# A change to a kernel

A Trainium2 kernel in raw Bass. Each change is traced through the code before it is run; then its result is given, and at the end why.

## The inputs

From the reference program:

~~~python
D_MODEL = 1024
BATCH = 1
SEQ = 2048
DEPTH = 2
EPS = 1e-6
GLA_HEADS = 4
GLA_DK = 64
GLA_DV = 128
GLA_GATE_RANK = 16
GLA_TAU = 16.0
GLA_CHUNK = 64
GLA_WIDTH = GLA_HEADS * GLA_DV
MLA_HEADS = 4
MLA_Q_RANK = 256
MLA_KV_RANK = 128
MLA_NOPE = 128
MLA_ROPE = 64
MLA_V = 128
MLA_QBLOCK = 128
MLA_WIDTH = MLA_HEADS * MLA_V
ROPE_THETA = 10000.0
SG_GROUPS = 8
SG_WIDTH = 2 * D_MODEL
SG_CHUNK = 128
N_EVEN = (DEPTH + 1) // 2
N_ODD = DEPTH // 2
EVEN_SPLITS = (GLA_HEADS * GLA_DK, GLA_HEADS * GLA_DK, GLA_WIDTH, GLA_GATE_RANK, GLA_GATE_RANK, GLA_WIDTH,
               MLA_Q_RANK, MLA_KV_RANK, MLA_ROPE, MLA_WIDTH)
EVEN_IN = sum(EVEN_SPLITS)
ODD_IN = 3 * SG_WIDTH
kernel_name = "hybrid_gla_mla_gmlp_encoder"
_drawn_inputs = setup_inputs
def setup_inputs(seed: int = 0) -> dict:
    key = jax.random.key(seed)
    ks = jax.random.split(key, 32)
    nrm = lambda k, shape, s: jax.random.normal(k, shape, jnp.float32) * s
    gain = lambda k, shape: 1.0 + nrm(k, shape, 0.02)
    D = D_MODEL
    x = nrm(ks[0], (BATCH, SEQ, D), 1.0)
    c = nrm(ks[1], (BATCH, D), 1.0)
    positions = jnp.arange(SEQ, dtype=jnp.int32)[None, :] + jax.random.randint(ks[2], (BATCH, 1), 0, 1024, jnp.int32)
    return {
        "x": x,
        "c": c,
        "positions": positions,
        "w_mod": nrm(ks[3], (DEPTH, D, 3 * D), 0.5 * D ** -0.5),
        "b_mod": nrm(ks[4], (DEPTH, 3 * D), 0.1),
        "g_pre": gain(ks[5], (DEPTH, D)),
        "g_post": gain(ks[6], (DEPTH, D)),
        "w_in_e": nrm(ks[7], (N_EVEN, D, EVEN_IN), D ** -0.5),
        "gla_w_gate_f": nrm(ks[8], (N_EVEN, GLA_GATE_RANK, GLA_HEADS * GLA_DK), GLA_GATE_RANK ** -0.5),
        "gla_b_gate_f": nrm(ks[9], (N_EVEN, GLA_HEADS * GLA_DK), 0.5),
        "gla_w_gate_b": nrm(ks[10], (N_EVEN, GLA_GATE_RANK, GLA_HEADS * GLA_DK), GLA_GATE_RANK ** -0.5),
        "gla_b_gate_b": nrm(ks[11], (N_EVEN, GLA_HEADS * GLA_DK), 0.5),
        "gla_g_norm": gain(ks[12], (N_EVEN, GLA_DV)),
        "mla_g_q": gain(ks[13], (N_EVEN, MLA_Q_RANK)),
        "mla_w_uq": nrm(ks[14], (N_EVEN, MLA_Q_RANK, MLA_HEADS * (MLA_NOPE + MLA_ROPE)), MLA_Q_RANK ** -0.5),
        "mla_g_kv": gain(ks[15], (N_EVEN, MLA_KV_RANK)),
        "mla_w_ukv": nrm(ks[16], (N_EVEN, MLA_KV_RANK, MLA_HEADS * (MLA_NOPE + MLA_V)), MLA_KV_RANK ** -0.5),
        "w_out_e": nrm(ks[17], (N_EVEN, GLA_WIDTH + MLA_WIDTH, D), (GLA_WIDTH + MLA_WIDTH) ** -0.5),
        "w_in_o": nrm(ks[18], (N_ODD, D, ODD_IN), D ** -0.5),
        "sg_g_norm": gain(ks[19], (N_ODD, SG_WIDTH)),
        "sg_b_norm": nrm(ks[20], (N_ODD, SG_WIDTH), 0.02),
        "sg_w_s": nrm(ks[21], (N_ODD, SG_GROUPS, SG_CHUNK, SG_CHUNK), SG_CHUNK ** -0.5),
        "sg_b_s": 1.0 + nrm(ks[22], (N_ODD, SG_GROUPS, SG_CHUNK), 0.1),
        "w_out_o": nrm(ks[23], (N_ODD, SG_WIDTH, D), SG_WIDTH ** -0.5),
    }
def setup_inputs(seed=0):
    import zlib
    import numpy as np
    out = dict(_drawn_inputs(seed))
    spreads = {}
    factors = {'g_pre': 3.381,
     'g_post': 6.079,
     'gla_g_norm': 8.0,
     'mla_g_q': 8.0,
     'mla_g_kv': 8.0,
     'sg_g_norm': 8.0,
     'sg_b_norm': 8.0,
     'sg_b_s': 2.708}
    for name, (base, spread) in spreads.items():
        noise = np.random.default_rng([zlib.crc32(name.encode()), seed]).standard_normal(out[name].shape)
        drawn = base * np.exp(spread * noise) if base else spread * noise
        out[name] = __import__('jax').numpy.asarray(drawn.astype(out[name].dtype))
    for name, factor in factors.items():
        out[name] = (out[name] * factor).astype(out[name].dtype)
    return out
~~~

## The kernel

This version passes the check below. Parts that the changes do not touch are left out, as marked.

~~~python
from contextlib import ExitStack
import numpy as np
import concourse.bass as bass
from concourse import mybir
F32 = mybir.dt.float32
F32R = mybir.dt.float32r
I32 = mybir.dt.int32
ALU = mybir.AluOpType
ACT = mybir.ActivationFunctionType
AX = mybir.AxisListType.X
ds = bass.ds
P = 128
D = 1024
S = 2048
KD = D // P
NT = S // P
# ... lines 17 to 20 left out
MH, NOPE, ROPE, MV = 4, 128, 64, 128
QR, KVR = 256, 128
SGW = 2048
# ... lines 24 to 32 left out
O_RKR = 2 * RANK
# ... lines 34 to 39 left out
def emit(nc, a, out):
# ... lines 41 to 46 left out
    x1 = scratch("x1", (S, D))
    gla_vs = scratch("gla_vs", (NT, P, GH * DV + 2 * DV))
    gla_a = scratch("gla_a", (NT, P, GH, P))
    sg_v = scratch("sg_v", (S, SGW))
    sgT = scratch("sgT", (CT, P, S))
    with ExitStack() as ctx:
        def sem(name):
            return ctx.enter_context(nc.semaphore(name))
        def at(name, off, shape, dt=F32):
            return nc.alloc_sbuf_tensor_at(name, shape, dt, offset=off)
        K = 1024
        base = (nc.sbuf_base + 63) // 64 * 64
        ident = at("ident", base, [P, P])
        ones = at("ones", base + 512, [P, P])
        mod_a = at("mod_a", base + 1024, [P, 2, KD])
        mod_b = at("mod_b", base + 1088, [P, 2, KD])
        cvec = at("cvec", base + 1152, [P, KD])
        gpre = at("gpre", base + 1184, [P, 2, KD])
        small = at("small", base + 1248, [P, 80])
        gate = at("gate", base + 1568, [P, 2, D])
        negh = at("negh", base + 1568 + 8 * K, [P, 16])
        zero = at("zero", base + 1632 + 8 * K, [P, 8])
        eps = small[:, 52:53]
        H0 = base + 1664 + 8 * K
        hTh = at("hTh", H0, [P, KD, S], F32R)
        hTl = at("hTl", H0 + 64 * K, [P, KD, S], F32R)
        X0 = H0 + 128 * K
        macc0 = at("macc0", X0, [P, 2 * D])
        mw0 = at("mw0", X0 + 8 * K, [P, 4, D])
        whi0 = at("whi0", X0, [P, 2, KD, P], F32R)
        wlo0 = at("wlo0", X0 + 8 * K, [P, 2, KD, P], F32R)
        wraw0 = at("wraw0", X0 + 16 * K, [P, 2, D])
        xt = at("xt", X0 + 24 * K, [P, 2, 4, D])
# ... lines 80 to 85 stand in the diff
        W0, W1 = (wraw0, whi0, wlo0), (wraw1, whi1, wlo1)
        PS = ctx.enter_context(nc.psum_tensor("PS", [P, 8, 512], F32))
# ... lines 88 to 90 left out
        def const_load(sp):
            sp.dma_start(cvec[:, :], a["cvec"]).then_inc(s_const, 16)
            sp.dma_start(ident[:, :], a["cst"][:, C_ID:C_ID + P]).then_inc(s_const, 16)
# ... lines 94 to 107 left out
        s_mod = sem("s_mod")
        def mod_rows(sp):
            for l in range(2):
                sp.dma_start(gate[:, l, :], a["gpost"][l:l + 1, :].broadcast_to([P, D])).then_inc(s_gp, 16)
            sp.wait_ge(s_mz, 1)
            sp.dma_start(macc0[0:1, :], a["bmod"][0:1, 0:2 * D]).then_inc(s_gp, 16)
        def mod_load(sp, n):
# ... lines 115 to 117 left out
            sp.dma_start(mw0[:, n % 4, :], a["wmod"][0, k * P:(k + 1) * P, half * D:(half + 1) * D]).then_inc(s_mw[n % 4], 16)
# ... lines 119 to 137 left out
        def mod_end(dve, l):
            dve.wait_ge(s_mps, l + 1)
            dve.scalar_tensor_tensor(mod_a[:, l, :], PS[:, 0, KD:2 * KD], 1.0, gpre[:, l, :], ALU.add, ALU.mult
                                     ).then_inc(s_mod, 1)
            dve.tensor_copy(mod_b[:, l, :], PS[:, 0, 0:KD]).then_inc(s_mod, 1)
        s_x = [sem("s_x0"), sem("s_x1")]
        s_sq = sem("s_sq")
        s_rs = sem("s_rs")
        s_xn = sem("s_xn")
# ... lines 147 to 162 stand in the diff
        def norm_act_front(act, g):
            act.wait_ge(s_x[g % 2], 16 * (g // 2 + 1))
            for t in range(4):
                n = 4 * g + t
# ... lines 167 to 178 stand in the diff
                act.wait_ge(s_mod, 2 * l + 2)
            if k % 2 == 0:
# ... lines 181 to 193 stand in the diff
            pool.wait_ge(s_sq, 4 * (g + 1))
            pool.tensor_scalar(small[:, r], small[:, c], 1.0 / D, EPS, ALU.mult, ALU.add).then_inc(s_rs, 1)
            pool.wait_ge(s_rs, 2 * g + 1)
            pool.tensor_tensor(small[:, r], small[:, r], negh[:, 0:4], ALU.pow).then_inc(s_rs, 1)
        def norm_pool_scale(pool, g):
            pool.wait_ge(s_rs, 2 * g + 2)
            if g:
                pool.wait_ge(s_tp, 8 * g)
# ... lines 202 to 207 stand in the diff
                k = (m + 1) % 8
                dve.wait_ge(s_tp, m + 2)
                if m % 32 == 0:
# ... lines 211 to 223 stand in the diff
            if k == 0:
# ... lines 225 to 235 stand in the diff
        s_wlo = sem("s_wlo")
        s_pb = sem("s_pb")
        s_pev = sem("s_pev")
        s_pst = [sem("s_pst0"), sem("s_pst1")]
        def tile_load(sp, name, g, i, s, w):
            sp.wait_ge(s_wlo, g + 1)
            sp.dma_start(w[0][:, s, :], a[name][ds(2 * i + s, 1), :, :].rearrange("a p f -> p (a f)")
                         ).then_inc(s_wr[s], 16)
        def tile_split(pool, g, h, s, w):
# ... lines 245 to 247 left out
            pool.wait_ge(s_pb, 16 if isinstance(g, int) and g == 2 else 4 * g + 4)
            pool.tensor_tensor(hi, w[0][:, s, :], zero[:, 0:1].broadcast_to([P, D]), ALU.add).then_inc(s_whi, 1)
            pool.wait_ge(s_whi, g + 1)
            pool.tensor_tensor(lo, w[0][:, s, :], hi.bitcast(F32), ALU.subtract).then_inc(s_wlo, 1)
        def tile_block(pe, s, tb, bank, w):
            b = slice(tb * 512, (tb + 1) * 512)
# ... lines 254 to 270 left out
        def proj_evict(act, j):
# ... lines 272 to 275 left out
            act.activation(pev[:, j % 2, :], PS[:, j % 2, :], ACT.Silu if g >= T_GZ else ACT.Copy).then_inc(s_pev, 1)
        def proj_block(pe, j):
# ... lines 278 to 280 left out
            if j < 8:
                pe.wait_ge(s_hl, 8 * (tb + 1))
# ... lines 283 to 368 left out
        def gates_load(sp):
            sp.wait_ge(s_tp, 32)
            sp.wait_ge(s_hl, 32)
            for dst, src in ((gw2[:, :], a["w2"]), (gb2[:, :], a["b2"]), (ggn[:, :], a["gnorm"]),
                             (gmask[:, :], a["cst"][:, C_MASK:C_INVF])):
                sp.dma_start(dst, src).then_inc(s_gc, 16)
# ... lines 375 to 391 left out
        def gates_act(act, i):
# ... lines 393 to 395 left out
            for u in range(2):
                act.wait_ge(s_gl, 2 * i + u + 1)
                act.activation(gt1[:, u, :], PS[:, 2 + 2 * (i % 2) + u, :], ACT.Abs, bias=gb2[:, n:n + 1]).then_inc(s_ga, 1)
# ... lines 399 to 401 left out
            act.activation(gt1[:, :, :], gt1[:, :, :], ACT.Ln, bias=1.0).then_inc(s_ga, 2)
        def gates_dve_start(dve):
            dve.wait_ge(s_tp, 32)
            dve.wait_ge(s_hl, 32)
# ... lines 406 to 410 left out
        def gates_dve(dve, i):
# ... lines 412 to 420 left out
            dve.tensor_tensor(gt2[:, :, :], gt2[:, :, :], gt1[:, :, :], ALU.subtract).then_inc(s_gmin, 2)
# ... lines 422 to 463 left out
        def level_fe(sp, t, p):
            s, tok = t % 2 * 2 + p, slice(t * P, (t + 1) * P)
# ... lines 466 to 472 left out
            sp.dma_start(l_fe[:, o + 2 * P:o + 3 * P], cumT[p, :, tok]).then_inc(s_ll[s], 16)
        def level_kq(sp, t, p):
            s, tok = t % 2 * 2 + p, slice(t * P, (t + 1) * P)
# ... lines 476 to 515 left out
        def level_pe(pe, y):
# ... lines 517 to 521 left out
            pe.sem_inc(s_mlb, 1)
# ... lines 523 to 868 left out
        def rope_keys(sp):
            for dst, r in ((kr32, 0), (krs, 1)):
                for half in range(4):
                    src = O_RKR + ROPE // 2 * ((half + r) % 2)
# ... lines 873 to 1041 left out
        def lat_pe(pe, t, part):
# ... lines 1043 to 1045 left out
            for n in LAT_USES[ph][part]:
# ... lines 1047 to 1057 left out
                if n == 0:
                    pe.wait_ge(s_psq, 2 * tb + 2)
                    for u in range(4):
                        tok = slice(u * P, (u + 1) * P)
# ... lines 1062 to 1086 left out
        def main_sp(sp):
            def load(t):
                s, tok = t % 4, slice(t * P, (t + 1) * P)
                if t >= 4:
                    sp.wait_ge(s_mo, t - 3)
                    sp.wait_ge(s_mc, t - 3)
                sp.dma_start(m_fe[:, s].rearrange("p d h c -> p (d h) c"), cumT[0:4, :, tok].rearrange("n p c -> p n c")
                             ).then_inc(s_ml[s], 16)
                sp.dma_start(m_kq[:, s].rearrange("p h w c -> p (h w) c"), projT[T_GK:T_GK + 4, :, tok].rearrange("n p c -> p n c")
                             ).then_inc(s_ml[s], 16)
                sp.dma_start(m_vs[:, s, :], gla_vs[t, :, :]).then_inc(s_ml[s], 16)
                sp.wait_ge(s_las[0], 16 * (t + 1))
                sp.wait_ge(s_las[1], 16 * (t + 1))
                sp.dma_start(attT[:, s, :, :], gla_a[t, :, :, :]).then_inc(s_ml[s], 16)
# ... lines 1101 to 1105 left out
            def store(t):
                sp.wait_ge(s_mgz, t + 1)
                sp.dma_start(mixT[0:GH, :, t * P:(t + 1) * P].rearrange("h p c -> p h c"), og[:, t % 2, :, :]
                             ).then_inc(s_mst[t % 2], 16)
# ... lines 1110 to 1336 left out
        def piece_pe(pe, h, n, bank):
# ... lines 1338 to 1343 left out
            else:
                for t in range(4):
                    tok, o = slice((4 * n - 16 + t) * P, (4 * n - 15 + t) * P), PS[:, bank, t * P:(t + 1) * P]
# ... lines 1347 to 1393 left out
        def mod1_load(sp, h, i, u):
            l, c = (0, 2 * D + u * 512) if h == MH - 1 else (1, (2 * h + u) * 512)
            sp.wait_ge(s_macc, i * 2 + (h * NT + u + 2 * KD - 1))
            sp.dma_start(mw1[:, u, :], a["wmod"][l:l + 1, ds(i * P, P), c:c + 512].rearrange("a p f -> (a p) f")).then_inc(s_mw[u], 16)
        def mod1_sum(dve, h, i, u):
# ... lines 1399 to 1403 left out
            dve.scalar_tensor_tensor(acc, mw1[:, u, :], cvec[:, ds(i, 1)], acc, ALU.mult, ALU.add).then_inc(s_macc, 1)
# ... lines 1405 to 1411 left out
        def mod1_end(dve):
            mod_end(dve, 1)
            for bank, m, j in ((1, 1, 0), (2, 1, 1), (3, 0, 0), (4, 0, 1)):
                g = gate[:, m, j * 512:(j + 1) * 512]
                dve.tensor_tensor(g, PS[:, bank, :], g, ALU.mult).then_inc(s_mod, 1)
        def attn_pe(pe):
# ... lines 1418 to 1443 left out
            def values(h, I, c):
# ... lines 1445 to 1448 left out
                for k in range(4 * c, 4 * c + 4):
                    o, tok = PS[:, 6, 0:2 * P], slice(k * P, (k + 1) * P)
# ... lines 1451 to 1454 left out
            def step(h, i, fill):
                I = i + h * NP_
                first = isinstance(i, int) and i == 0
                for u in range(2):
                    N = i * 2 + (h * NT + u)
                    turned = not (h == 0 and first and u == 0)
                    before = not (h == 0 and first)
# ... lines 1462 to 1513 left out
        def attn_act(act):
            def exps(N, i, u, b):
# ... lines 1516 to 1518 left out
                act.activation(pb_[:, u, blk(b)], PS[:, b, :], ACT.Exp, bias=nm[:, u:u + 1],
                               scale=rq2[:, 0, ds(i * 2 + u, 1)], accum_out=rs4[:, u, b:b + 1]).then_inc(s_exp, 1)
            def his(N, J, u, c):
                act.wait_ge(s_T, N * 4 + c + 9)
                act.wait_ge(s_O, J * 4 + (c + 1 if u == 0 else 4))
                act.activation(pth[:, 4 * c:4 * c + 4, u * P:(u + 1) * P], PS[:, 4 + c % 2, :].rearrange("p (k q) -> p k q", k=4),
                               ACT.Copy).then_inc(s_hi, 1)
            def step(h, i, fill):
                I = i + h * NP_
                for u in range(2):
                    N = i * 2 + (h * NT + u)
# ... lines 1530 to 1566 left out
        def attn_dve(dve):
# ... lines 1568 to 1582 left out
            def los(N, u, c):
                dve.wait_ge(s_hi, N * 4 + c + 1)
                o = slice(4 * c, 4 * c + 4), slice(u * P, (u + 1) * P)
                dve.tensor_tensor(ptl[:, o[0], o[1]], PS[:, 4 + c % 2, :].rearrange("p (k q) -> p k q", k=4),
                                  pth[:, o[0], o[1]].bitcast(F32), ALU.subtract).then_inc(s_lo, 1)
# ... lines 1588 to 1596 left out
            def step(h, i, fill):
                I = i + h * NP_
                for u in range(2):
                    N = i * 2 + (h * NT + u)
# ... lines 1601 to 1640 left out
        def attn_pool(pool):
            def split(N, I, u):
                pool.wait_ge(s_qi[u], I * 16 + 16)
                pool.wait_ge(s_S, N * 4 + 4)
                pool.tensor_tensor(qsl[:, u, 0:3:2, :], qraw[:, u, :, :],
                                   zero[:, 0:1].unsqueeze(1).broadcast_to([P, 2, P]), ALU.add).then_inc(s_q, 1)
                pool.wait_ge(s_q, N * 3 + 7)
                pool.tensor_tensor(qsl[:, u, 1, :], qraw[:, u, 0, :], qsl[:, u, 0, :].bitcast(F32), ALU.subtract).then_inc(s_q, 1)
                pool.wait_ge(s_q, N * 3 + 8)
                pool.tensor_tensor(qsl[ROPE:P, u, 2, :], qraw[ROPE:P, u, 1, :], qsl[ROPE:P, u, 2, :].bitcast(F32), ALU.subtract
                                   ).then_inc(s_q, 1)
                pool.wait_ge(s_q, N * 3 + 9)
            def diagonal(N, I, u):
                pool.wait_ge(s_rinv, N * 2 + 2)
                pool.wait_ge(s_rb, I + 1)
                pool.tensor_tensor(diag[:, u, :], ident[:, :], rinv[:, u:u + 1].broadcast_to([P, P]), ALU.mult).then_inc(s_dg, 1)
# ... lines 1657 to 1665 left out
        def attn_sp(sp):
# ... lines 1667 to 1669 left out
            def query(N, u):
                sp.wait_ge(s_q, N * 3 + 3)
                sp.dma_start(qraw[:, u, :, :], q_all[:, :, ds(N * P, P)].rearrange("w p q -> p w q")).then_inc(s_qi[u], 16)
# ... lines 1673 to 1676 left out
            def store(h, i, I):
                sp.wait_ge(s_oe, I + 2)
                sp.dma_start(mixT[h + GH, :, ds(i * (2 * P), 2 * P)], ost[:, :]
                             ).then_inc(s_ast, 16)
            def step(h, i, last):
                I = i + h * NP_
# ... lines 1683 to 1694 left out
            for h in range(MH):
                step(h, 0, False)
                with sp.Fori(1, NP_ - (h == MH - 1)) as i:
                    step(h, i, False)
            step(MH - 1, NP_ - 1, True)
            def last_store():
                store(MH - 1, NP_ - 1, MH * NP_ - 1)
                sp.wait_ge(s_ast, 16 * MH * NP_ + 16)
            return last_store
# ... lines 1704 to 1706 left out
        OX = (H0 + 64 * K, X0)
        OL = (24, 32)
        O_W = [dict(h=at("ow_h%d" % l, H0, [P, OK[l], D], F32R), lo=at("ow_l%d" % l, H0 + OK[l] * 4 * K, [P, OK[l], D], F32R),
                    f=at("of_%d" % l, OX[l], [P, OF[l], OK[l], P]), fh=at("of_h%d" % l, OX[l] + 8 * K, [P, 2, OK[l], P], F32R),
                    fl=at("of_l%d" % l, OX[l] + OL[l] * K, [P, 2, OK[l], P], F32R),
# ... lines 1712 to 1718 stand in the diff
        ossq = small[:, 50:52]
        s_owr = [sem("s_owr0"), sem("s_owr1")]
# ... lines 1721 to 1730 left out
        s_oz = sem("s_oz")
        s_ost = [sem("s_ost0"), sem("s_ost1")]
# ... lines 1733 to 1735 left out
            return (OK[0] + NT - O_G) * l + OK[l] + t - O_G
        def tile_loop(eng, step, last=NT):
# ... lines 1738 to 1744 stand in the diff
            for k in range(2):
                sp.dma_start(o["wr"][:, k, :], w[k]).then_inc(s_owr[k], 16)
            if l == 0:
                sp.wait_ge(s_macc, 2 * KD + MH * NT)
            for k in range(OK[l]):
                c = o_c(l, k)
                if k == 2 and before:
                    before()
# ... lines 1753 to 1759 left out
            def load_f(t, u):
                sp.wait_ge(s_ofl, o_f(l, t) + 1 - OF[l])
                sp.dma_start(o["f"][:, u % OF[l], :, :], feat[:, :, ds(t * P, P)].rearrange("k p c -> p k c")
                             ).then_inc(s_of[u], 16)
            def load_x(t, u):
                sp.wait_ge(s_oz, (NT * l + t) * 2 + 2)
                sp.dma_start(o["x"][:, u, :], res[ds(t * P, P), :]).then_inc(s_ox[u], 16)
            def store(t, u):
                sp.wait_ge(s_oz, (NT * l + t) * 2 + 6)
                sp.dma_start(out[ds(t * P, P), :], o["y"][:, u, :]).then_inc(s_ost[u], 16)
            def step(t, i, u):
                if not isinstance(t, int) or t < NT - 1:
                    load_f(t + 1, 1 - u)
                store(t - 2, u)
                load_x(t, u)
# ... lines 1775 to 1780 stand in the diff
                load_x(t + 2, t % 2)
                if t == 1:
                    load_f(6, 0)
# ... lines 1784 to 1794 stand in the diff
                act.wait_ge(s_owr[c % 2], 32 * (c // 2 + 1))
                act.activation(o["h"][:, k, :], o["wr"][:, c % 2, :], ACT.Copy).then_inc(s_owh, 1)
                if k >= 2:
                    act.wait_ge(s_ok, c - 1)
                act.activation(o["gh"][:, c % 2, :], o["gr"][:, c % 2, :], ACT.Copy).then_inc(s_ofh, 1)
            def split(t, i, u):
                act.wait_ge(s_of[u], (6 * l + i - 1) * 16)
                if isinstance(t, int) and t < O_G + 2:
                    if t == O_G + 1:
                        act.wait_ge(s_ok, o_c(l, OK[l]))
                else:
                    act.wait_ge(s_om, NT * l + t - 1)
                act.activation(o["fh"][:, u, :, :], o["f"][:, u % OF[l], :, :], ACT.Copy).then_inc(s_ofh, 1)
            def squares(t, i, u, bank=None):
                act.wait_ge(s_om, NT * l + t + 1)
                if l or not isinstance(t, int) or t >= 2:
                    act.wait_ge(s_ost[u], (i + NT // 2 * l) * 16)
                b = 4 * u if bank is None else bank
                act.activation(o["y"][:, u, :], PS[:, b:b + 2, :].rearrange("p b f -> p (b f)"), ACT.Square,
                               scale=D ** -0.5, accum_out=ossq[:, u:u + 1]).then_inc(s_osq, 1)
            def step(t, i, u):
                split(t, i, u)
                squares(t - 2, i - 1, u)
            split(4, 2, 0)
            squares(0, 0, 0, 0)
            squares(1, 0, 1, 2)
# ... lines 1821 to 1826 stand in the diff
            squares(NT - 2, NT // 2 - 1, 0)
            squares(NT - 1, NT // 2 - 1, 1)
        def out_pool(pool, l, between=None):
            o = O_W[l]
            for k in range(OK[l]):
                c = o_c(l, k)
                pool.wait_ge(s_ofh, o_f(l, O_G) - OK[l] + k + 1)
                pool.tensor_tensor(o["gl"][:, c % 2, :], o["gr"][:, c % 2, :], o["gh"][:, c % 2, :].bitcast(F32),
                                   ALU.subtract).then_inc(s_ofl, 1)
            def split(t, i, u):
                pool.wait_ge(s_ofh, o_f(l, t) + 1)
                pool.tensor_tensor(o["fl"][:, u, :, :], o["f"][:, u % OF[l], :, :], o["fh"][:, u, :, :].bitcast(F32),
                                   ALU.subtract).then_inc(s_ofl, 1)
            def rstd(t, i, u):
                n = NT * l + t
                pool.wait_ge(s_osq, n + 1)
                pool.tensor_tensor(ors[:, u:u + 1], ossq[:, u:u + 1], eps, ALU.add).then_inc(s_or, 1)
                pool.wait_ge(s_or, n * 2 + 1)
                pool.tensor_tensor(ors[:, u:u + 1], ors[:, u:u + 1], negh[:, 0:1], ALU.pow).then_inc(s_or, 1)
            def step(t, i, u):
                split(t, i, u)
                rstd(t - 2, i - 1, u)
            split(4, 2, 0)
            rstd(0, 0, 0)
            rstd(1, 0, 1)
            split(5, 2, 1)
            rstd(2, 1, 0)
            rstd(3, 1, 1)
            tile_loop(pool, step)
            if between:
# ... lines 1857 to 1863 stand in the diff
                dve.wait_ge(s_owh, c + 1)
                dve.tensor_tensor(o["lo"][:, k, :], o["wr"][:, c % 2, :], o["h"][:, k, :].bitcast(F32), ALU.subtract
                                  ).then_inc(s_owl, 1)
            def tile(t, i, u, bank=None):
                n, b = NT * l + t, 4 * u if bank is None else bank
                dve.wait_ge(s_or, n * 2 + 2)
                dve.scalar_tensor_tensor(o["y"][:, u, :], PS[:, b:b + 2, :].rearrange("p b f -> p (b f)"),
                                         ors[:, u:u + 1], gate[:, l, :], ALU.mult, ALU.mult).then_inc(s_oz, 1)
                dve.wait_ge(s_oz, n * 2 + 5)
                dve.wait_ge(s_ox[u], (i + NT // 2 * l) * 16 + 16)
# ... lines 1874 to 1879 stand in the diff
            if between:
                between()
            tile(NT - 2, NT // 2 - 1, 0)
            tile(NT - 1, NT // 2 - 1, 1)
        def out_pe(pe, l):
            w = O_W[l]
            if l == 0:
                pe.wait_ge(s_mod, 8)
            for k in range(OK[l]):
# ... lines 1889 to 1891 left out
                for t in range(O_G):
                    tok = slice(t * P, (t + 1) * P)
                    for half in range(2):
                        o, f = PS[:, 2 * t + half, :], slice(half * 512, half * 512 + 512)
                        pe.matmul(o, w["gh"][:, c % 2, tok], w["h"][:, k, f], start=(k == 0), stop=False)
                        pe.matmul(o, w["gh"][:, c % 2, tok], w["lo"][:, k, f], start=False, stop=False)
# ... lines 1898 to 1903 left out
            pe.sem_inc(s_ok, 1)
            def tile(t, u):
                n = NT * l + t
                pe.wait_ge(s_ofl, o_f(l, t) + 1)
                if isinstance(t, int):
                    pe.wait_ge(s_oz, (NT * l + 2 * u) * 2 + 6)
                else:
                    pe.wait_ge(s_oz, n * 2 + 2)
                for k in range(OK[l]):
                    for half in range(2):
                        o, c = PS[:, 4 * u + half, :], slice(half * 512, half * 512 + 512)
                        pe.matmul(o, w["fh"][:, u, k, :], w["h"][:, k, c], start=(k == 0), stop=False)
                        pe.matmul(o, w["fh"][:, u, k, :], w["lo"][:, k, c], start=False, stop=False)
                        mm = pe.matmul(o, w["fl"][:, u, k, :], w["h"][:, k, c], start=False, stop=(k == OK[l] - 1))
                mm.then_inc(s_om, 1)
            for u in range(2):
                tile(O_G + u, u)
            with pe.Fori(O_G // 2 + 1, NT // 2) as i:
                for u in range(2):
                    tile(i * 2 + u, u)
        NV = SGW // 512
        vsr = at("vsr", X0, [P, KD, 512])
        vsh = at("vsh", X0 + 16 * K, [P, KD, 512], F32R)
# ... lines 1927 to 1935 stand in the diff
        s_vk = sem("s_vk")
        s_vp = sem("s_vp")
        s_vev = sem("s_vev")
# ... lines 1939 to 1989 stand in the diff
            dve.wait_ge(s_vbn, NV * NT + 4)
            for t in range(NT):
                dve.bn_aggr(vmv[:, t, :], vst[:, t, :, :].rearrange("p n s -> p (n s)")).then_inc(s_vs, 1)
            dve.wait_ge(s_vs, NT + 2)
            dve.scalar_tensor_tensor(vnm[:, :], vmv[:, :, 0], -1.0, vrs[:, :], ALU.mult, ALU.mult).then_inc(s_vs, 1)
        def v_pool(pool):
            pool.wait_ge(s_vs, NT)
            pool.tensor_scalar(vrs[:, :], vmv[:, :, 1], EPS, None, ALU.add).then_inc(s_vs, 1)
# ... lines 1998 to 2022 stand in the diff
        vm = at("vm", X0 + 4 * K, [P, NT, P])
        sw = at("sw", X0 + 12 * K, [P, SG_G * P])
# ... lines 2025 to 2041 left out
        def uz_sp(sp):
            for j in range(4):
                sp.wait_ge(s_vst[j], E_vst + 16 * NV * NT // 4 + 1)
            sp.wait_ge(s_vp, NV * NT)
            for dst, src in ((sw[:, :], a["sgw"]), (sbs[:, :], a["sgbs"].broadcast_to([P, SG_G * P])),
                             (sgg[:, :], a["sgg"]), (sgb[:, :], a["sgb"])):
                sp.dma_start(dst, src).then_inc(s_uc, 16)
            for s in range(2):
                tile_load(sp, "wuz", N_TILES + s, 0, s, W1)
            def load_v(c):
                sp.wait_ge(s_um, E_um + c * 4)
                sp.dma_start(vm[:, :, :], sg_v[:, ds(c * P, P)].rearrange("(t p) c -> p t c", p=P)).then_inc(s_uv, 16)
            def store(c):
                sp.wait_ge(s_umz, E_umz + c * 4 + 6)
                sp.dma_start(sgT[ds(c, 1), :, :].rearrange("a p f -> p (a f)"), mT[:, :]).then_inc(s_ust, 16)
# ... lines 2057 to 2115 left out
        def uz_pe(pe):
# ... lines 2117 to 2121 left out
            pe.wait_ge(s_vev, NV * NT + 2)
            with pe.Fori(0, CT // 2) as grp:
                for half in range(2):
# ... lines 2125 to 2129 left out
                    for t in range(NT):
# ... lines 2131 to 2133 left out
                        mm = pe.matmul(PS[:, 4 + t // 4, t % 4 * P:t % 4 * P + P], vm[:, t, :], sw[:, ds(grp * P, P)],
# ... lines 2135 to 2143 left out
        def _(sp):
            start_sp(sp)
            proj_sp(sp)
# ... lines 2147 to 2156 stand in the diff
            out_sp(sp, 1, out, before=last_store)
            for u in range(2):
                sp.wait_ge(s_ost[u], 16 * NT)
        @block.gpsimd
        def _(pool):
            const_pool(pool)
            pool.sem_inc(s_wlo, 2)
            pool.wait_ge(s_set, 4)
            start_pool(pool)
            proj_pool(pool)
            main_pool(pool)
# ... lines 2168 to 2178 stand in the diff
        @block.scalar
        def _(act):
            const_act(act)
            start_act(act)
            proj_act(act)
# ... lines 2184 to 2196 stand in the diff
            out_act(act, 1)
        @block.vector
        def _(dve):
# ... lines 2200 to 2202 left out
            dve.sem_inc(s_lo, 2)
            dve.sem_inc(s_oe, 1)
            dve.sem_inc(s_rz, 1)
# ... lines 2206 to 2215 stand in the diff
            uz_dve(dve)
            out_dve(dve, 1)
        @block.tensor
        def _(pe):
            pe.sem_inc(s_pb, 8)
# ... lines 2221 to 2223 left out
            pe.sem_inc(s_S, 8)
            pe.sem_inc(s_T, 8)
# ... lines 2226 to 2235 stand in the diff
def lay_out(x, c, positions, w_mod, b_mod, g_pre, g_post, w_in_e, gla_w_gate_f, gla_b_gate_f,
            gla_w_gate_b, gla_b_gate_b, gla_g_norm, mla_g_q, mla_w_uq, mla_g_kv, mla_w_ukv, w_out_e,
# ... lines 2238 to 2240 left out
    def tile(w, cols):
        return w[:, cols].reshape(-1, P, len(cols)).transpose(1, 0, 2).reshape(P, -1)
    we = np.concatenate([w_in_e[0], np.zeros((D, 1), f)], axis=1)
# ... lines 2244 to 2272 left out
        "wv": c_(np.stack([tile(w_in_o[0], SGW + 512 * n + r(512)) for n in range(4)])),
# ... lines 2274 to 2290 left out
~~~

## The check

Each version is built for the chip and then run in the instruction-level simulator with its race detector on. The run must end, and the outputs must be finite and agree with the reference within bounds. A version can fail by a data race, a semaphore race, a deadlock, NaN or inf, wrong values, a read of memory that it has not written, or a refusal by the build. The simulator fills memory that was never written with NaN and refuses most reads of bytes that still belong to an earlier tile.

## Change 1, to the kernel above

~~~diff
--- before.py
+++ after.py
@@ -80,6 +80,10 @@
         pev = at("pev", X0 + 56 * K, [P, 2, 512])
         nt32 = at("nt32", X0 + 60 * K, [P, 4, 512])
         ndiag = at("ndiag", X0 + 68 * K, [P, 4, P])
+        xt4 = at("xt4", H0 + 112 * K, [P, 4, D])
+        xt5 = at("xt5", X0, [P, 4, D])
+        nt1 = at("nt1", X0 + 58 * K, [P, 4, 512])
+        junk1 = at("junk1", X0 + 66 * K, [P, D])
         wraw1 = at("wraw1", X0 + 24 * K, [P, 2, D])
         whi1 = at("whi1", X0 + 32 * K, [P, 2, KD, P], F32R)
         wlo1 = at("wlo1", X0 + 40 * K, [P, 2, KD, P], F32R)
@@ -147,16 +151,21 @@
         s_tp = sem("s_tp")
         s_hh = sem("s_hh")
         s_hl = sem("s_hl")
+        def x_tile(g, t):
+            return xt[:, g % 2, t, :] if g < 4 else (xt4 if g == 4 else xt5)[:, t, :]
         def norm_load(sp, l, groups):
             src = a["x"] if l == 0 else x1
             for g in groups:
                 q = g % 4
-                if g >= 2:
+                if l == 0 and g >= 2:
                     sp.wait_ge(s_tp, 8 * (g - 1))
+                if g >= 6:
+                    sp.wait_ge(s_tp, 8 * g)
                 if l:
                     for u in range(2):
                         sp.wait_ge(s_ost[u], 32 * (q + 1))
-                sp.dma_start(xt[:, g % 2, :, :], src[q * 512:(q + 1) * 512, :].rearrange("(t p) d -> p t d", p=P)
+                dst = xt[:, g % 2, :, :] if l == 0 else (xt4 if g == 4 else xt5)[:, :, :]
+                sp.dma_start(dst, src[q * 512:(q + 1) * 512, :].rearrange("(t p) d -> p t d", p=P)
                              ).then_inc(s_x[g % 2], 16)
         s_h32 = [sem("s_h32a"), sem("s_h32d")]
         junk = hTl[:, 6:8, 3 * 512:4 * 512]
@@ -167,12 +176,15 @@
                 if n:
                     act.wait_ge(s_sq, n)
                 c = 32 + 4 * (g % 2) + t
-                act.activation(junk, xt[:, g % 2, t, :].rearrange("p (a b) -> p a b", a=2), ACT.Square,
+                act.activation(junk if g < 4 else junk1[:, :].rearrange("p (a b) -> p a b", a=2),
+                               x_tile(g, t).rearrange("p (a b) -> p a b", a=2), ACT.Square,
                                accum_out=small[:, c:c + 1]).then_inc(s_sq, 1)
         def h_block(m):
             return (m % 8, slice((m // 8 % 4) * 512, (m // 8 % 4 + 1) * 512))
         def h_bank(m):
-            return 2 + m % 32 % 6
+            return (2, 3, 6, 7, 4, 5)[m % 32 % 6]
+        def nt(l):
+            return nt1 if l else nt32
         def norm_act(act, m):
             l, (k, b) = m // 32, h_block(m)
             if m % 32 == 0:
@@ -181,13 +193,13 @@
                 act.wait_ge(s_tp, m + 1)
                 if m >= 4:
                     act.wait_ge(s_hl, m - 3)
-                act.activation(nt32[:, m % 4, :], PS[:, h_bank(m), :], ACT.Identity, bias=mod_b[:, l, k:k + 1],
+                act.activation(nt(l)[:, m % 4, :], PS[:, h_bank(m), :], ACT.Identity, bias=mod_b[:, l, k:k + 1],
                                scale=mod_a[:, l, k:k + 1]).then_inc(s_h32[0], 1)
                 act.activation(hTh[:, k, b], PS[:, h_bank(m), :], ACT.Identity, bias=mod_b[:, l, k:k + 1],
                                scale=mod_a[:, l, k:k + 1]).then_inc(s_hh, 1)
             else:
                 act.wait_ge(s_h32[1], m // 2 + 1)
-                act.activation(hTh[:, k, b], nt32[:, m % 4, :], ACT.Copy).then_inc(s_hh, 1)
+                act.activation(hTh[:, k, b], nt(l)[:, m % 4, :], ACT.Copy).then_inc(s_hh, 1)
         def norm_pool_front(pool, g):
             c = slice(32 + 4 * (g % 2), 36 + 4 * (g % 2))
             r = slice(40 + 4 * (g % 2), 44 + 4 * (g % 2))
@@ -202,6 +214,11 @@
             for t in range(4):
                 r = 40 + 4 * (g % 2) + t
                 pool.tensor_tensor(ndiag[:, t, :], ident[:, :], small[:, r:r + 1].broadcast_to([P, P]), ALU.mult).then_inc(s_xn, 1)
+        def norm_dve_scale(dve, g):
+            dve.wait_ge(s_rs, 2 * g + 2)
+            for t in range(4):
+                r = 40 + 4 * (g % 2) + t
+                dve.tensor_scalar(x_tile(g, t), x_tile(g, t), small[:, r:r + 1], None, ALU.mult).then_inc(s_xn, 1)
         def norm_dve(dve, g):
             l = g // 4
             for m in range(8 * g, 8 * g + 8, 2):
@@ -211,13 +228,13 @@
                     dve.wait_ge(s_mod, 2 * l + 2)
                 if m >= 4:
                     dve.wait_ge(s_hl, m - 2)
-                dve.tensor_scalar(nt32[:, (m + 1) % 4, :], PS[:, h_bank(m + 1), :], mod_a[:, l, k:k + 1], mod_b[:, l, k:k + 1],
+                dve.tensor_scalar(nt(l)[:, (m + 1) % 4, :], PS[:, h_bank(m + 1), :], mod_a[:, l, k:k + 1], mod_b[:, l, k:k + 1],
                                   ALU.mult, ALU.add).then_inc(s_h32[1], 1)
                 for n in (m, m + 1):
                     k, b = h_block(n)
                     dve.wait_ge(s_h32[n % 2], n // 2 + 1)
                     dve.wait_ge(s_hh, n + 1)
-                    dve.tensor_tensor(hTl[:, k, b], nt32[:, n % 4, :], hTh[:, k, b].bitcast(F32), ALU.subtract
+                    dve.tensor_tensor(hTl[:, k, b], nt(l)[:, n % 4, :], hTh[:, k, b].bitcast(F32), ALU.subtract
                                       ).then_inc(s_hl, 1)
         def norm_pe(pe, m):
             g, k = m // 8, m % 8
@@ -225,11 +242,14 @@
                 pe.wait_ge(s_xn, 4 * (g + 1))
             if m % 32 >= 6:
                 pe.wait_ge(s_hl, m - 5)
-            elif m == 34:
+            elif m == 36:
                 pe.wait_ge(s_oz, 2 * NT + 4)
             for t in range(4):
-                mm = pe.matmul(PS[:, h_bank(m), t * P:(t + 1) * P], xt[:, g % 2, t, k * P:(k + 1) * P], ndiag[:, t, :],
-                               start=True, stop=True)
+                o, x = PS[:, h_bank(m), t * P:(t + 1) * P], x_tile(g, t)[:, k * P:(k + 1) * P]
+                if g < 4:
+                    mm = pe.matmul(o, x, ndiag[:, t, :], start=True, stop=True)
+                else:
+                    mm = pe.transpose(o, x, ident[:, :])
             mm.then_inc(s_tp, 1)
         s_wr = [sem("s_wr0"), sem("s_wr1")]
         s_whi = sem("s_whi")
@@ -1712,7 +1732,7 @@
                     gh=at("og_h%d" % l, OX[l] + (OL[l] + 8) * K, [P, 2, 512], F32R),
                     gl=at("og_l%d" % l, OX[l] + (OL[l] + 12) * K, [P, 2, 512], F32R),
                     x=at("oxt%d" % l, OX[l] + (40, 48)[l] * K, [P, 2, D]),
-                    y=at("oy%d" % l, X0 + (8, 56)[l] * K, [P, 2, D]),
+                    y=at("oy%d" % l, X0 + (48, 56)[l] * K, [P, 2, D]),
                     wr=at("owr%d" % l, X0 + (60, 24)[l] * K, [P, 2, D]),
                     gr=at("ogr%d" % l, X0 + (56, 64)[l] * K, [P, 2, 512])) for l in range(2)]
         ors = small[:, 48:50]
@@ -1738,7 +1758,7 @@
             with eng.Fori(O_G // 2 + 1, last // 2) as i:
                 for u in range(2):
                     step(i * 2 + u, i, u)
-        def out_sp(sp, l, out, between=None, before=None):
+        def out_sp(sp, l, out, between=None, before=None, after=None):
             feat, res, w, o = (mixT, sgT)[l], (a["x"], x1)[l], a[("woe", "woo")[l]], O_W[l]
             if l == 0:
                 sp.wait_ge(s_kp, 8 * MH)
@@ -1775,6 +1795,8 @@
             load_f(4, 0)
             load_x(0, 0)
             load_x(1, 1)
+            if after:
+                after()
             load_f(5, 1)
             for t in range(O_G):
                 store(t, t % 2)
@@ -1784,11 +1806,11 @@
             tile_loop(sp, step, NT - 4)
             for t in range(NT - 4, NT):
                 step(t, t // 2, t % 2)
-                if between and t in (NT - 4, NT - 1):
-                    between(t == NT - 1)
+                if between and t in (NT - 4, NT - 3):
+                    between(t - NT + 4)
             for t in (NT - 2, NT - 1):
                 store(t, t % 2)
-        def out_act(act, l, between=None):
+        def out_act(act, l, between=None, after=None):
             o = O_W[l]
             for k in range(OK[l]):
                 c = o_c(l, k)
@@ -1821,6 +1843,8 @@
             split(5, 2, 1)
             squares(2, 1, 0, 4)
             squares(3, 1, 1, 6)
+            if after:
+                after()
             tile_loop(act, step)
             if between:
                 between()
@@ -1857,7 +1881,7 @@
                 between()
             rstd(NT - 2, NT // 2 - 1, 0)
             rstd(NT - 1, NT // 2 - 1, 1)
-        def out_dve(dve, l, between=None):
+        def out_dve(dve, l, between=None, after=None):
             o = O_W[l]
             for k in range(OK[l]):
                 c = o_c(l, k)
@@ -1874,6 +1898,8 @@
                 dve.tensor_tensor(o["y"][:, u, :], o["y"][:, u, :], o["x"][:, u, :], ALU.add).then_inc(s_oz, 1)
             for t in range(O_G):
                 tile(t, t // 2, t % 2, 2 * t)
+            if after:
+                after()
             with dve.Fori(O_G // 2, NT // 2 - 1) as i:
                 for u in range(2):
                     tile(i * 2 + u, i, u)
@@ -1927,9 +1953,9 @@
         vsl = at("vsl", X0 + 32 * K, [P, KD, 512], F32R)
         vev = at("vev", X0 + 48 * K, [P, 4, 512])
         vst = at("vst", X0 + 56 * K, [P, NT, NV, 6])
-        vmv = at("vmv", X0 + 66 * K, [P, NT, 2])
-        vrs = at("vrs", X0 + 66 * K + 128, [P, NT])
-        vnm = at("vnm", X0 + 66 * K + 192, [P, NT])
+        vmv = at("vmv", X0 + 57 * K + 512, [P, NT, 2])
+        vrs = at("vrs", X0 + 70 * K, [P, NT])
+        vnm = at("vnm", X0 + 70 * K + 64, [P, NT])
         s_vr = sem("s_vr")
         s_vhi = sem("s_vhi")
         s_vlo = sem("s_vlo")
@@ -1939,51 +1965,91 @@
         s_vbn = sem("s_vbn")
         s_vst, E_vst = s_lk, 8 * NT
         s_vs = sem("s_vs")
+        def v_load(sp, n):
+            if isinstance(n, int) and n == 0:
+                sp.wait_ge(s_mod, 8)
+            else:
+                sp.wait_ge(s_vlo, n * KD)
+            sp.dma_start(vsr[:, :, :], a["wv"][ds(n, 1), :, :].rearrange("a p (k c) -> (a p) k c", k=KD)).then_inc(s_vr, 16)
         def v_sp(sp):
-            def load(n):
-                sp.wait_ge(s_vlo, n * KD)
-                sp.dma_start(vsr[:, :, :], a["wv"][ds(n, 1), :, :].rearrange("a p (k c) -> (a p) k c", k=KD)).then_inc(s_vr, 16)
-            def stores(n):
+            def store(n, t):
+                sp.wait_ge(s_vev, n * NT + t + 3)
+                sp.dma_start(sg_v[t * P:(t + 1) * P, ds(n * 512, 512)], vev[:, t % 4, :]).then_inc(s_vst[t % 4], 16)
+            norm_load(sp, 1, (6,))
+            for t in range(4):
+                store(0, t)
+            norm_load(sp, 1, (7,))
+            for t in range(4, 8):
+                store(0, t)
+            sp.wait_ge(s_tp, 64)
+            v_load(sp, 1)
+            for t in range(8, NT):
+                store(0, t)
+            with sp.Fori(1, NV - 1) as n:
+                v_load(sp, n + 1)
                 for t in range(NT):
-                    sp.wait_ge(s_vev, n * NT + t + 3)
-                    sp.dma_start(sg_v[t * P:(t + 1) * P, ds(n * 512, 512)], vev[:, t % 4, :]).then_inc(s_vst[t % 4], 16)
-            load(0)
-            with sp.Fori(0, NV - 1) as n:
-                load(n + 1)
-                stores(n)
-            stores(NV - 1)
+                    store(n, t)
+            for t in range(NT):
+                store(NV - 1, t)
+        def v_act_split(act, n):
+            act.wait_ge(s_vr, n * 16 + 16)
+            for k in range(KD):
+                act.wait_ge(s_vk, n * KD + k + 1)
+                act.activation(vsh[:, k, :], vsr[:, k, :], ACT.Copy).then_inc(s_vhi, 1)
         def v_act(act):
-            def split(n):
-                act.wait_ge(s_vr, n * 16 + 16)
-                for k in range(KD):
-                    act.wait_ge(s_vk, n * KD + k + 1)
-                    act.activation(vsh[:, k, :], vsr[:, k, :], ACT.Copy).then_inc(s_vhi, 1)
             def evac(n, t):
                 act.wait_ge(s_vp, n * NT + t + 1)
                 act.wait_ge(s_vbn, n * NT + t + 1)
                 act.wait_ge(s_vst[t % 4], n * 64 + E_vst + 16 * (t // 4) + 1)
                 act.activation(vev[:, t % 4, :], PS[:, t % 2, :], ACT.Gelu).then_inc(s_vev, 1)
-            split(0)
-            with act.Fori(0, NV - 1) as n:
+            for m in range(32, 48):
+                norm_act(act, m)
+            for g in (6, 7):
+                t0 = 4 * (g - 6)
+                evac(0, t0)
+                evac(0, t0 + 1)
+                norm_act_front(act, g)
+                evac(0, t0 + 2)
+                evac(0, t0 + 3)
+                for m in range(8 * g, 8 * g + 8):
+                    norm_act(act, m)
+            for t in range(8, NT - 1):
+                evac(0, t)
+            v_act_split(act, 1)
+            evac(0, NT - 1)
+            with act.Fori(1, NV - 1) as n:
                 for t in range(NT - 1):
                     evac(n, t)
-                split(n + 1)
+                v_act_split(act, n + 1)
                 evac(n, NT - 1)
             for t in range(NT):
                 evac(NV - 1, t)
+        def v_dve_split(dve, n):
+            for k in range(KD):
+                dve.wait_ge(s_vhi, n * KD + k + 1)
+                dve.tensor_tensor(vsl[:, k, :], vsr[:, k, :], vsh[:, k, :].bitcast(F32), ALU.subtract).then_inc(s_vlo, 1)
         def v_dve(dve):
-            def split(n):
-                for k in range(KD):
-                    dve.wait_ge(s_vhi, n * KD + k + 1)
-                    dve.tensor_tensor(vsl[:, k, :], vsr[:, k, :], vsh[:, k, :].bitcast(F32), ALU.subtract).then_inc(s_vlo, 1)
             def stats(n, t):
                 dve.wait_ge(s_vev, n * NT + t + 3)
                 dve.bn_stats(vst[:, t, ds(n, 1), :].rearrange("p a s -> p (a s)"), vev[:, t % 4, :]).then_inc(s_vbn, 1)
-            split(0)
-            with dve.Fori(0, NV - 1) as n:
+            for g in (4, 5):
+                norm_dve(dve, g)
+            for g in (6, 7):
+                t0 = 4 * (g - 6)
+                stats(0, t0)
+                stats(0, t0 + 1)
+                norm_dve_scale(dve, g)
+                stats(0, t0 + 2)
+                stats(0, t0 + 3)
+                norm_dve(dve, g)
+            for t in range(8, NT - 1):
+                stats(0, t)
+            v_dve_split(dve, 1)
+            stats(0, NT - 1)
+            with dve.Fori(1, NV - 1) as n:
                 for t in range(NT - 1):
                     stats(n, t)
-                split(n + 1)
+                v_dve_split(dve, n + 1)
                 stats(n, NT - 1)
             for t in range(NT):
                 stats(NV - 1, t)
@@ -1998,25 +2064,40 @@
             pool.wait_ge(s_vs, NT + 1)
             pool.tensor_tensor(vrs[:, :], vrs[:, :], negh[:, 0:NT], ALU.pow).then_inc(s_vs, 1)
         def v_pe(pe):
-            with pe.Fori(0, NV) as n:
-                for t in range(NT):
-                    pe.wait_ge(s_vev, n * NT + t + 1)
-                    tok, o = slice(t * P, (t + 1) * P), PS[:, t % 2, :]
-                    for k in range(KD):
-                        if t == 0:
-                            pe.wait_ge(s_vlo, n * KD + k + 1)
-                        pe.matmul(o, hTh[:, k, tok], vsh[:, k, :], start=(k == 0), stop=False)
-                        pe.matmul(o, hTh[:, k, tok], vsl[:, k, :], start=False, stop=False)
-                        mm = pe.matmul(o, hTl[:, k, tok], vsh[:, k, :], start=False, stop=(k == KD - 1))
-                        if t == NT - 1:
-                            if k < KD - 1:
-                                mm.then_inc(s_vk, 1)
-                            else:
-                                mm.then_inc(s_vp, 1)
-                        elif k == KD - 1:
+            def tile(n, t):
+                pe.wait_ge(s_vev, n * NT + t + 1)
+                tok, o = slice(t * P, (t + 1) * P), PS[:, t % 2, :]
+                for k in range(KD):
+                    if t == 0:
+                        pe.wait_ge(s_vlo, n * KD + k + 1)
+                    pe.matmul(o, hTh[:, k, tok], vsh[:, k, :], start=(k == 0), stop=False)
+                    pe.matmul(o, hTh[:, k, tok], vsl[:, k, :], start=False, stop=False)
+                    mm = pe.matmul(o, hTl[:, k, tok], vsh[:, k, :], start=False, stop=(k == KD - 1))
+                    if t == NT - 1:
+                        if k < KD - 1:
+                            mm.then_inc(s_vk, 1)
+                        else:
                             mm.then_inc(s_vp, 1)
+                    elif k == KD - 1:
+                        mm.then_inc(s_vp, 1)
+            def last(n):
                 pe.wait_ge(s_vp, n * NT + NT)
                 pe.sem_inc(s_vk, 1)
+            for m in range(32, 48):
+                norm_pe(pe, m)
+            for t in range(NT):
+                if t % 4 == 0:
+                    pe.wait_ge(s_hl, 8 * (t // 4 + 5))
+                tile(0, t)
+                if t in (3, 7):
+                    g = t // 4 + 6
+                    for m in range(8 * g, 8 * g + 8):
+                        norm_pe(pe, m)
+            last(0)
+            with pe.Fori(1, NV) as n:
+                for t in range(NT):
+                    tile(n, t)
+                last(n)
         uT = at("uT", X0 + 48 * K, [P, S])
         mT = at("mT", X0 + 56 * K, [P, S])
         zT = at("zT", X0, [P, 2, 512])
@@ -2147,10 +2228,9 @@
             main_sp(sp)
             sp.sem_inc(s_ast, 16)
             last_store = attn_sp(sp)
-            out_sp(sp, 0, x1, lambda j: norm_load(sp, 1, (4 + j,)), last_store)
-            norm_load(sp, 1, range(6, 8))
             for j in range(4):
                 sp.sem_inc(s_vst[j], 1)
+            out_sp(sp, 0, x1, lambda j: norm_load(sp, 1, (4 + j,)), last_store, lambda: v_load(sp, 0))
             v_sp(sp)
             sp.sem_inc(s_ust, 1)
             last_store = uz_sp(sp)
@@ -2168,11 +2248,9 @@
             pool.sem_inc(s_q, 6)
             pool.sem_inc(s_dg, 2)
             attn_pool(pool)
-            out_pool(pool, 0, lambda: (norm_pool_front(pool, 4), norm_pool_scale(pool, 4), norm_pool_front(pool, 5)))
-            norm_pool_scale(pool, 5)
+            out_pool(pool, 0, lambda: (norm_pool_front(pool, 4), norm_pool_front(pool, 5)))
             for g in (6, 7):
                 norm_pool_front(pool, g)
-                norm_pool_scale(pool, g)
             v_pool(pool)
             uz_pool(pool)
             out_pool(pool, 1)
@@ -2184,13 +2262,8 @@
             main_act(act)
             act.sem_inc(s_exp, 4)
             attn_act(act)
-            out_act(act, 0, lambda: (norm_act_front(act, 4), norm_act_front(act, 5)))
-            for g in range(4, 8):
-                for m in range(8 * g, 8 * g + 8):
-                    norm_act(act, m)
-                if g < 6:
-                    norm_act_front(act, g + 2)
             act.sem_inc(s_vev, 2)
+            out_act(act, 0, lambda: (norm_act_front(act, 4), norm_act_front(act, 5)), lambda: v_act_split(act, 0))
             v_act(act)
             act.sem_inc(s_uz, 4)
             uz_act(act)
@@ -2206,10 +2279,8 @@
             attn_dve(dve)
             dve.sem_inc(s_umu, 1)
             dve.sem_inc(s_oz, 4)
-            out_dve(dve, 0)
-            for g in range(4, 8):
-                norm_dve(dve, g)
             dve.sem_inc(s_vbn, 4)
+            out_dve(dve, 0, lambda: (norm_dve_scale(dve, 4), norm_dve_scale(dve, 5)), lambda: v_dve_split(dve, 0))
             v_dve(dve)
             dve.sem_inc(s_ume, 4)
             dve.sem_inc(s_umz, 2)
@@ -2226,10 +2297,8 @@
             pe.sem_inc(s_O, 4)
             pe.sem_inc(s_rb, 1)
             attn_pe(pe)
+            pe.sem_inc(s_vk, 8)
             out_pe(pe, 0)
-            for m in range(32, 64):
-                norm_pe(pe, m)
-            pe.sem_inc(s_vk, 8)
             v_pe(pe)
             uz_pe(pe)
             out_pe(pe, 1)
~~~

### Trace

1. Hunks in order.
   - New tiles: xt4 at H0+112K (16K), xt5 at X0 (16K), nt1 at X0+58K..66K, junk1 at X0+66K..70K.
   - x_tile and norm_load: l=1 loads go to xt4/xt5, and the s_tp wait remains only for g>=6.
   - norm_act_front, norm_act and norm_dve switch to junk1 and nt1. h_bank becomes (2,3,6,7,4,5).
   - norm_dve_scale is new: in-place scaling that increments s_xn. norm_pe transposes for g>=4, and its s_oz wait moves from m=34 to m=36.
   - oy0 moves from X0+8K to X0+48K. Hooks `after` are added, and `between` fires at t=12 and t=13.
   - vmv, vrs and vnm move. The v_* functions interleave panel n=0 with norm groups 4..7.
   - The seeds of s_vst, s_vev, s_vbn and s_vk move before out_*(0).

2. Space. vrs/vnm end at X0+70K+128. From base: 1664+8192+131072+71680+128 = 212736, against about 212,800, so about 100 bytes remain. The other buffers of the uz phase near 70K are left out.

3. PSUM banks. In out 0, tile 14 uses banks 0,1 and tile 15 uses banks 4,5. Banks 2,3,6,7 were last used by tiles 1 and 3. m=32..35 take 2,3,6,7. m=36,37 take 4,5 behind `pe.wait_ge(s_oz, 2 * NT + 4)` = 36 = seed 4 + 32, which is tile 15's last add. From m=38 on, the s_hl wait of m-5 frees the bank of m-6. v tile (0,0) writes bank 0 after s_hl 40, which DVE raises after all of out 0. Banks are ordered.

4. Transpose. The old product was x.T @ diag(r). Now DVE multiplies rows by r in place and `pe.transpose(o, x, ident[:, :])` gives x.T in fp32. The values agree. DVE scaling of g waits s_rs 2g+2, and pool raised that after s_sq 4(g+1), so ACT's squares have finished reading. PE waits s_xn 4(g+1): 16 from pool, then 20 and 24 from DVE. Counts agree.

5. Does xt4 collide with hTl? xt4 is hTl[:,6:8,:]. m=38 writes hTl[6,0:512], the bytes of xt4[0,0:512], read by m=32..35. m=39 writes the bytes of xt4[2,0:512], likewise read by m<=35. Both come after s_tp 39 or more. Group 5 writes hTl only after group 4's transposes. out 0's x tile ends at H0+112K, just below xt4.

6. vsr and xt5 share X0..16K.
   - v_load(0) is issued after load_f(4,0), which waits for s_ofl 7. That needs pool, ACT and PE inside out 0, and PE needs DVE's lo. The attention buffers are therefore finished.
   - norm_load(5) waits s_ost 64 on both slots. Store 6 follows DVE tile 6, which follows v_dve_split(0) in DVE's FIFO, and that waited s_vhi.
   - Each store is issued only after squares waited for the previous store in its slot, so 64 means tiles 0..7.
   - norm_load(6) waits s_tp 48, norm_load(7) waits 56, and v_load(1) waits 64. All are ordered.

7. Deadlock check around `between`. SP issues loads 4 and 5 at t=12 and 13 without waiting for the fronts, then load_f(15) at t=14. ACT finishes step 15, then runs fronts 4 and 5, pool follows, and DVE scales before tile 14. squares(14) waits s_ost[0] 112, store 12, which DVE tile 12 released before its scaling. ACT's v split needs s_vr and s_vk 1..8 (seed 8), both available. In v, SP's store(0,t) and norm_load(6)/(7) interleave as ACT does: evac 0..3 surround front 6, and stores 0..3 come after load 6. PE emits tiles 0..3 before group 6. There is no cycle.

8. small columns. ACT front 6 rewrites 32..35 after norm_act m<48, hence after PE waited s_xn 24 and so after pool's front. Pool front 6 rewrites 40..43 after s_sq 28, later than DVE's scaling of group 4. Ordered.

9. The moved oy0. `y=at("oy%d" % l, X0 + (48, 56)[l] * K, [P, 2, D])` puts slot 0 at X0+48K..52K and slot 1 at 52K..56K. `vev = at("vev", X0 + 48 * K, [P, 4, 512])` covers X0+48K..56K, the same bytes. The last readers of oy0 are the DMAs store(14) and store(15), which raise s_ost[0] and s_ost[1] to 128 on completion. The first writer of vev is evac(0,0), at slot 0. Which wait orders evac(0,0) after store(14) completes?
   - evac(0,0) waits s_vp 1, s_vbn 1 (seed 4) and s_vst[0] 129 (128 from earlier plus seed 1). The last two are met without any out-0 store.
   - s_vp 1 comes from PE tile (0,0), which waits s_vev 1 (seed 2), s_vlo 8 and s_hl 40.
   - s_hl 40 goes back to s_tp, s_xn 24, s_rs 12, s_sq 24 and s_x for groups 4 and 5, whose loads waited s_ost 32 and 64.
   - m=36 waits s_oz 36, which says DVE has produced y for tile 15, not that its DMA has read it.
   - squares(14) waited s_ost[0] 112, one short of store 14.

10. Does a later step of ACT close it? evac(0,1) also precedes front 6. Front 6 waits s_x[0] 64, from norm_load(6), which waited only s_ost 96. It is issued after the stores on SP, but the Trainium skill's DMA page says that completion is not FIFO per issuing engine. So evac(0,2) over slot 1 is also unordered against store(15). Only norm_load(7) waits s_ost 128, and ACT sees that at front 7, after evac(0,0..3). In the old code y sat at X0+8K, and vsr was loaded there by SP after that 128 wait, while evac came after front 7. The change removes this ordering.

11. Other reuse at X0+48K. DVE's own y writes finish before s_oz 36, so only the DMA reads are open. nt1 and junk1 cover wr0/gr0, which were consumed before s_om. These are closed.

12. Weighing. The values, counts and banks agree. The open access is evac(0,0) writing vev over oy0 slot 0 while store(14) may still be reading it. In time the DMA would probably be finished long before, so the values should come out right, but no semaphore chain says so. A race detector that goes by ordering should report a data race between the store's read and ACT's Gelu write. If it looked only at overlap in time, the version would probably pass.

Verdict before the run: it fails with a data race (chance of passing: 17 in 100).

### Result

The version failed with a data race.

~~~text
RaceCondition: Single-core race (core 0)
WRITE(vev_187) without proper synchronization with prior op READ(oy0_170) that updates s_ost0 to 128, but this WRITE only waited on s_ost0 >= 112. The prior op is SDMA packets on HWDGE queue of SP (qSPDynamicHW) engines 0,1,2,3,4,5,6,7,8,9,10,11,12,13,14,15 (#779 on engine 0).
Prior Instruction I-1782 :  SP DMACopy wait:S[s_oz]>=34 out=[dt.float32@x1_set+1835008:[[1024, 128], [1, 1024]]] in=[dt.float32@oy0_170_set:[[2048, 128], [1, 1024]]] queue=qSPDynamicHW mode=Copy oob_is_err=True cce_op=AluOpType.bypass single_packet=False ant_dge_precooked=True  update:S[s_ost0]+=16
Current Instruction I-5049 : ACT Activation wait:S[s_lk0]>=129 out=[dt.float32@vev_187_set:[[2048, 128], [1, 512]]] in=[dt.float32@PS_set:[[4096, 128], [1, 512]], 0, 1, 0] func=ActivationFunctionType.Gelu  update:S[s_vev]++1
~~~

## Trying a fix

Step 9 found it: the SP read of oy0 that brings s_ost0 to 128 is store(14), ACT's knowledge stops at 112, and s_lk0 >= 129 is the s_vst[0] wait of evac(0,0). Step 10 adds slot 1. Two ACT waits for 128, before the first Gelu, must order vev.

~~~diff
--- before.py
+++ after.py
@@ -2005,4 +2005,6 @@
             for m in range(32, 48):
                 norm_act(act, m)
+            for u in range(2):
+                act.wait_ge(s_ost[u], 8 * NT)
             for g in (6, 7):
                 t0 = 4 * (g - 6)
~~~

Each slot gets eight stores of 16 in out 0, so 128 is the full count and covers store(14) and store(15). SP issues both before v_sp, and they need only s_oz, which DVE raises from squares ACT has finished, so no cycle arises. No space changes. The remaining risk is a second fault hidden behind this one, in the interleaved groups 6 and 7 or in the moved vrs and vmv beside left-out uz tiles. Chance of passing: 83 in 100.

The patched version passed the check.

The patched version passed the check; it was not run on a chip. The patch cures the fault: evac(0,0) can no longer write vev before stores 14 and 15 have finished reading. It gives up a little overlap: the first two evacuations touch only slot 0 of oy0, yet now also wait for store(15), whose slot is first rewritten by evac(0,2). The two waits were tested together, so neither is proven alone by a run. By the code, the wait on `s_ost[0]` closes the reported race, and "Two ACT waits for 128" asks for one too many. Slot 1 needs no second wait, because `evac(0, 2)` follows front 6, whose wait for s_x[0] 64 already orders the read of store(15), as the hindsight explains.

## Why change 1 failed

The rule that decides is in the Trainium skill's page on DMA: only the full completion increment shows that a DMA has finished, so neither its producer's count nor the previous store's completion orders a reuse of its source.

Before the change the output tile lay at X0+8K, under `vsr`. SP reloaded those bytes only after `norm_load` had waited for every store of out 0, and no store of out 0 read the bytes of `vev`.

On a chip nothing holds the Gelu back either, so x1 rows could be corrupted whenever the DMA is late. How often is not run.

The trace in hindsight. The forecast before the run was right, by the reported cause: step 9 names the pair of store and evacuation that the message reports.

Step 1's "the s_tp wait remains only for g>=6" holds for the l=1 loads alone: `if l == 0 and g >= 2` keeps one for l=0 too.

Step 10 is false where it calls `evac(0, 2)` unordered against store(15). Front 6 comes before `evac(0, 2)` and waits for s_x[0] 64, the full completion of `norm_load` for group 6. SP issues that load after store(15) on the same queue, and both transfers have 128 partitions and so use all 16 engines. Within each ring a later packet's write comes after an earlier packet's read, so the load's full completion shows that store(15) has finished reading. Completion that is not FIFO does not undo this order. `evac(0, 0)` and `evac(0, 1)` come before front 6 and lack it.

The other counts recompute (s_oz 36, s_hl 40, s_xn 24, 212736 bytes). The patched version's pass supports steps 3 to 8 in the simulator. Its two waits are on counts that stores 14 and 15 reach; SP issues both before `v_sp`, and they need nothing that ACT does after these waits, so step 7's lack of a cycle holds.

To carry over. When a change moves a buffer that HWDGE DMAs read onto bytes another engine writes next, find that writer's own wait, direct or through a chain, for the last store's full completion count, or for the full completion of a later DMA whose writes follow the store's reads in every ring that the store uses; a wait for the store's producer or for the store before it does not order the reuse.
